# A change to a kernel

A Trainium2 kernel in Tile. Each change is traced through the code before it is run; then its result is given, and at the end why.

## The inputs

From the reference program:

~~~python
D_MODEL = 1024
BATCH = 1
SEQ = 512
DEPTH = 1
DEC_BATCH = 1
DEC_SEQ = 256
PAST_LEN = 128
RWKV_HEADS = 8
RWKV_HEAD_DIM = 64
RWKV_WIDTH = RWKV_HEADS * RWKV_HEAD_DIM
DECAY_LORA = 64
ICLR_LORA = 64
GATE_LORA = 128
RET_HEADS = 4
RET_HEAD_DIM = 128
RET_WIDTH = RET_HEADS * RET_HEAD_DIM
RET_CHUNK = 128
ROPE_BASE = 10000.0
D_FF = 2816
RWKV_COLS = 3 * RWKV_WIDTH + DECAY_LORA + ICLR_LORA + GATE_LORA
RET_COLS = 4 * RET_WIDTH
IN_COLS = RWKV_COLS + RET_COLS + 2 * D_MODEL
ALPHA = (2.0 * DEPTH) ** 0.25
BETA = (8.0 * DEPTH) ** -0.25
LN_EPS = 1e-5
RWKV_GN_EPS = 64e-5
RET_GN_EPS = 1e-6
F32 = jnp.float32
kernel_name = 'hybrid_rwkv7_retention_macaron_encoder'
_first_inputs = setup_inputs
_narrow_inputs = setup_inputs
~~~

The reference program's inputs, by name, type and shape:

~~~text
x_prompt: float32 [1, 512, 1024]
x_sample: float32 [1, 256, 1024]
ffn1_up: float32 [1, 1024, 5632]
ffn1_down: float32 [1, 2816, 1024]
ln1_g: float32 [1, 1024]
ln1_b: float32 [1, 1024]
w_in: float32 [1, 1024, 5888]
shift_prev: float32 [1, 1792]
shift_next: float32 [1, 1792]
rwkv_w0: float32 [1, 2, 512]
rwkv_w2: float32 [1, 2, 64, 512]
rwkv_a0: float32 [1, 2, 512]
rwkv_a2: float32 [1, 2, 64, 512]
rwkv_g2: float32 [1, 128, 512]
rwkv_k_k: float32 [1, 512]
rwkv_k_a: float32 [1, 512]
rwkv_r_k: float32 [1, 8, 64]
rwkv_lnx_g: float32 [1, 512]
rwkv_lnx_b: float32 [1, 512]
w_branch_a: float32 [1, 512, 1024]
w_branch_b: float32 [1, 512, 1024]
w_out: float32 [1, 1024, 1024]
ln2_g: float32 [1, 1024]
ln2_b: float32 [1, 1024]
ffn2_up: float32 [1, 1024, 5632]
ffn2_down: float32 [1, 2816, 1024]
ln3_g: float32 [1, 1024]
ln3_b: float32 [1, 1024]
~~~

## The kernel

This version passes the check below.

~~~python
from contextlib import ExitStack
import numpy as np
import concourse.bass as bass
import concourse.tile as tile
from concourse import mybir
F32 = mybir.dt.float32
F32R = mybir.dt.float32r
BF16 = mybir.dt.bfloat16
AF = mybir.ActivationFunctionType
ALU = mybir.AluOpType
AX = mybir.AxisListType
PSUM = bass.MemoryType.PSUM
DRAM = bass.MemoryType.DRAM
P = 128
D = 1024
KT = D // P
TP, TS = 512, 256
T = TP + TS
SEGS = ((0, TP), (TP, T))
FF = 2816
NF = FF // P
W = 512
NFT = W // P
NH = 64
C = 64
NC = T // C
RH = 4
ALPHA = 2.0 ** 0.25
LN_EPS = 1e-5
KAPPA = float(np.exp(-0.5))
RET_OFF = 384
RET_W = RET_OFF + TP
V_LN = {1: 0, 2: 16, 3: 32}
V_SP, V_SN, V_W0, V_A0 = 48, 62, 76, 84
V_KK, V_KA, V_RK, V_LG, V_LB = 92, 96, 100, 104, 108
NV = 112
class Builder:
    def __init__(self, ctx, tc, I, O, dbg=None):
        self.tc, self.nc, self.I, self.O, self.dbg = tc, tc.nc, I, O, dbg or {}
        self.const = ctx.enter_context(tc.tile_pool(name="const", bufs=1))
        self.wp = ctx.enter_context(tc.tile_pool(name="wp", bufs=2))
        self.xp = ctx.enter_context(tc.tile_pool(name="xp", bufs=8))
        self.dram = ctx.enter_context(tc.tile_pool(name="dr", bufs=1, space=DRAM))
        self.bp = None
        self.n = 0
    def nm(self, s):
        self.n += 1
        return f"{s}{self.n}"
    def psum(self, ctx, **bufs):
        self.pb = bufs
        self.ps = ctx.enter_context(self.tc.tile_pool(name=self.nm("ps"), bufs=1, space=PSUM))
    def pool(self, ctx, name, bufs):
        return ctx.enter_context(self.tc.tile_pool(name=self.nm(name), bufs=bufs))
    def b3(self, s, pool=None):
        return (pool or self.bp).tile([P, T], F32, tag="b3", name=self.nm(s))
    def mmps(self):
        return self.ps.tile([P, T], F32, tag="mm", name=self.nm("mm"), bufs=self.pb["mm"])
    def bank(self, tag="pc"):
        return self.ps.tile([P, 512], F32, tag=tag, name=self.nm(tag), bufs=self.pb[tag])
    def small(self, w, x):
        out = []
        for a, b in SEGS:
            ps = self.bank()[:, :b - a]
            self.nc.tensor.matmul(ps, w, x[:, a:b], start=True, stop=True)
            out.append((a, b, ps))
        return out
    def dump(self, key, ap, dst=None):
        if key in self.dbg:
            self.nc.sync.dma_start(self.dbg[key] if dst is None else dst(self.dbg[key]), ap)
    def load(self, name, shape, pool=None):
        t = (pool or self.const).tile(shape, F32, name=self.nm(name))
        self.nc.sync.dma_start(t, self.I[name])
        return t
    def consts(self):
        nc = self.nc
        self.vec = vec = self.load("vec", [P, NV])
        self.eps = self.const.tile([P, 4], F32, name="eps")
        for i, v in enumerate((4 * LN_EPS, LN_EPS, 64e-5, 1e-6)):
            nc.vector.memset(self.eps[:, i:i + 1], v)
        self.ones = self.const.tile([P, P], F32, name="ones")
        nc.vector.memset(self.ones, 1.0 / D)
        self.onesd = self.const.tile([P, P], F32, name="onesd")
        nc.vector.memset(self.onesd, 1.0 / P)
        self.ident = self.load("ident", [P, P])
        self.bones = self.load("bones", [P, P])
        self.bmean = self.const.tile([P, P], F32, name="bmean")
        nc.scalar.mul(self.bmean, self.bones, 1.0 / NH)
        self.mask = self.load("mask", [P, 1, 2, C])
        self.flip = self.load("flip", [C, C])
        self.vm = self.const.tile([P, 14], F32, name="vm")
        nc.vector.tensor_tensor(out=self.vm, in0=vec[:, V_SP:V_SP + 14], in1=vec[:, V_SN:V_SN + 14], op=ALU.add)
        nc.vector.tensor_scalar(self.vm, self.vm, -1.0, 1.0, ALU.mult, ALU.add)
        self.ka1 = self.const.tile([P, 4], F32, name="ka1")
        nc.vector.tensor_scalar(self.ka1, vec[:, V_KA:V_KA + 4], -1.0, 1.0, ALU.mult, ALU.add)
        self.ka2 = self.const.tile([P, 4], F32, name="ka2")
        nc.vector.tensor_scalar(self.ka2, self.ka1, 2.0, None, ALU.mult)
    def vcol(self, i):
        return self.vec[:, i:i + 1]
    def wtile(self, src, dims):
        nc = self.nc
        n = dims[0] * dims[1]
        raw = self.wp.tile([P, D], F32, tag="wr", name=self.nm("wr"))[:, :n]
        hi = self.wp.tile([P, D], F32R, tag="wh", name=self.nm("wh"))[:, :n]
        lo = self.wp.tile([P, D], F32R, tag="wl", name=self.nm("wl"))[:, :n]
        nc.sync.dma_start(raw.rearrange("p (a b) -> p a b", b=dims[1]), src)
        nc.scalar.copy(hi, raw)
        nc.vector.tensor_tensor(out=lo, in0=raw, in1=hi.bitcast(F32), op=ALU.subtract)
        return tuple(t.rearrange("p (a b) -> p a b", b=dims[1]) for t in (hi, lo))
    def split(self, src, hi, lo):
        self.nc.scalar.copy(hi, src)
        self.nc.vector.tensor_tensor(out=lo, in0=src, in1=hi.bitcast(F32), op=ALU.subtract)
    def mm3(self, ps, wt, xs, segs=SEGS):
        wh, wl = wt
        n = len(xs)
        for k, (xh, xl) in enumerate(xs):
            for i, (w, x) in enumerate(((wh, xh), (wh, xl), (wl, xh))):
                for a, b in segs:
                    o = ps[a, b] if isinstance(ps, dict) else ps[:, a:b]
                    self.nc.tensor.matmul(o, w[:, k], x[:, a:b], start=(k == 0 and i == 0),
                                          stop=(k == n - 1 and i == 2))
    def mmf(self, ps, w, x, segs=SEGS):
        for a, b in segs:
            self.nc.tensor.matmul(ps[:, a:b], w, x[:, a:b], start=True, stop=True)
    def proj(self, i):
        ps = self.mmps()
        self.mm3(ps, self.wtile(self.I["w_in"][i], (KT, P)), self.xs)
        return ps
    def xpair(self):
        h = self.xp.tile([P, T], F32R, tag="xh", name=self.nm("xh"))
        l = self.xp.tile([P, T], F32R, tag="xl", name=self.nm("xl"))
        return h, l
    def rsqrt(self, p, eps, o, t):
        nc = self.nc
        nc.scalar.activation(o, p, AF.Ln, bias=eps)
        nc.scalar.activation(o, o, AF.Exp, scale=-0.5)
        nc.vector.tensor_tensor(out=t, in0=o, in1=o, op=ALU.mult)
        nc.vector.scalar_tensor_tensor(out=t, in0=p, scalar=eps, in1=t, op0=ALU.add, op1=ALU.mult)
        nc.vector.scalar_tensor_tensor(out=o, in0=t, scalar=3.0, in1=o, op0=ALU.subtract, op1=ALU.mult)
    def layer_norm(self, pool, z, idx, eps_i, xs, seg, out=None):
        nc = self.nc
        g0 = V_LN[idx]
        a, b = seg
        n = b - a
        t2 = lambda s: pool.tile([P, TP], F32, tag="ln" + s, name=self.nm("ln"))[:, :n]
        acc, rs, tmp = t2("a"), t2("r"), t2("t")
        nc.vector.tensor_tensor(out=acc, in0=z[0][:, a:b], in1=z[1][:, a:b], op=ALU.add)
        for k in range(2, KT):
            nc.vector.tensor_tensor(out=acc, in0=acc, in1=z[k][:, a:b], op=ALU.add)
        mean = self.bank()[:, :n]
        nc.tensor.matmul(mean, self.ones, acc, start=True, stop=True)
        acc2 = t2("a")
        for k in range(KT):
            nc.vector.tensor_tensor(out=z[k][:, a:b], in0=z[k][:, a:b], in1=mean, op=ALU.subtract)
            dst = t2("s") if k else acc2
            nc.scalar.activation(dst, z[k][:, a:b], AF.Square)
            if k:
                nc.vector.tensor_tensor(out=acc2, in0=acc2, in1=dst, op=ALU.add)
        var = self.bank()[:, :n]
        nc.tensor.matmul(var, self.ones, acc2, start=True, stop=True)
        self.rsqrt(var, self.eps[:, eps_i:eps_i + 1], rs, tmp)
        for k in range(KT):
            zk = z[k][:, a:b]
            nc.vector.scalar_tensor_tensor(out=zk, in0=zk, scalar=-0.5, in1=rs, op0=ALU.mult, op1=ALU.mult)
            nc.scalar.activation(zk, zk, AF.Identity, bias=self.vcol(g0 + 8 + k), scale=self.vcol(g0 + k))
            if xs is not None:
                self.split(zk, xs[k][0][:, a:b], xs[k][1][:, a:b])
            if out is not None:
                nc.sync.dma_start(out[:, k, a:b], zk)
    def ffn(self, z, xs, up, down, after):
        nc = self.nc
        chunks, j = [], 0
        for n in (8, 7, 7):
            chunks.append(list(range(j, j + n)))
            j += n
        with ExitStack() as ctx:
            hp = self.pool(ctx, "hp", 9)
            hs = {}
            def do_up(j):
                pg = self.mmps()
                self.mm3(pg, self.wtile(up[j, :, 0], (KT, P)), xs)
                s = self.b3("s")
                nc.scalar.activation(s, pg, AF.Silu)
                pu = self.mmps()
                self.mm3(pu, self.wtile(up[j, :, 1], (KT, P)), xs)
                nc.vector.tensor_tensor(out=s, in0=s, in1=pu, op=ALU.mult)
                h = hp.tile([P, T], F32R, tag="hh", name=self.nm("hh"))
                l = hp.tile([P, T], F32R, tag="hl", name=self.nm("hl"))
                self.split(s, h, l)
                hs[j] = (h, l)
            def do_down(ci, segs=SEGS):
                ch = chunks[ci]
                a, b = segs[0][0], segs[-1][1]
                for n in range(KT):
                    ps = self.mmps()
                    self.mm3(ps, self.wtile(down[n, :, ch[0]:ch[-1] + 1], (len(ch), P)), [hs[j] for j in ch], segs)
                    if ci == 0:
                        nc.vector.scalar_tensor_tensor(out=z[n], in0=z[n], scalar=2.0 * ALPHA, in1=ps,
                                                       op0=ALU.mult, op1=ALU.add)
                    else:
                        nc.vector.tensor_tensor(out=z[n][:, a:b], in0=z[n][:, a:b], in1=ps[:, a:b], op=ALU.add)
            for ci, ch in enumerate(chunks):
                for q, j in enumerate(ch):
                    do_up(j)
                    if q == 0 and ci:
                        do_down(ci - 1)
            for seg in SEGS:
                do_down(len(chunks) - 1, (seg,))
                after(seg)
    def rope(self, ps, hi, lo):
        nc = self.nc
        sw, t = self.b3("sw", self.rb), self.b3("rt", self.rb)
        nc.scalar.copy(sw[0:NH], ps[NH:P])
        nc.scalar.copy(sw[NH:P], ps[0:NH])
        for a, b in SEGS:
            nc.vector.tensor_tensor(out=t[:, a:b], in0=ps[:, a:b], in1=self.cos[:, :b - a], op=ALU.mult)
            nc.vector.tensor_tensor(out=sw[:, a:b], in0=sw[:, a:b], in1=self.sin[:, :b - a], op=ALU.mult)
        nc.vector.tensor_tensor(out=t, in0=t, in1=sw, op=ALU.add)
        self.split(t, hi, lo)
    def ret_pools(self, ctx):
        rp = self.rp = self.pool(ctx, "rp", 1)
        self.rb = self.pool(ctx, "rb", 3)
        self.cos = self.load("cos", [P, TP], rp)
        self.sin = self.load("sin", [P, TP], rp)
    def ret_values(self, hp):
        nc, I, rp = self.nc, self.I, self.rp
        vh = rp.tile([P, 6, 256], F32R, tag="vh", name=self.nm("vh"))
        vl = rp.tile([P, 6, 256], F32R, tag="vl", name=self.nm("vl"))
        pv = []
        ws = []
        for kh in range(2):
            i = 22 + 2 * hp
            src = I["w_in"][i:i + 2, :, 4 * kh:4 * kh + 4].rearrange("w p k c -> p w k c")
            raw = self.wp.tile([P, 2, 4, P], F32, tag="wr", name=self.nm("wr"))
            wh = self.wp.tile([P, 2, 4, P], F32R, tag="wh", name=self.nm("wh"))
            wl = self.wp.tile([P, 2, 4, P], F32R, tag="wl", name=self.nm("wl"))
            for w in range(2):
                nc.sync.dma_start(raw[:, w], src[:, w])
            self.split(raw, wh, wl)
            ws.append((wh, wl))
        for tt in range(6):
            if tt % 3 == 0:
                pv.append(self.mmps())
            dst = pv[tt // 3][:, (tt % 3) * 256:(tt % 3) * 256 + 256]
            ts = slice(tt * P, tt * P + P)
            for k in range(KT):
                xh, xl = self.xs[k]
                wh, wl = ws[k // 4]
                for q, (x, w) in enumerate(((xh, wh), (xh, wl), (xl, wh))):
                    nc.tensor.matmul(dst, x[:, ts], w[:, :, k % 4], start=(k == 0 and q == 0),
                                     stop=(k == KT - 1 and q == 2))
            if tt % 3 < 2:
                continue
            g = tt // 3
            v = self.b3("v", self.rb)
            nc.scalar.copy(v, pv[g])
            mu = rp.tile([P, 6, 1], F32, tag="mu", name=self.nm("mu"))
            v3 = v.rearrange("p (a e) -> p a e", e=P)
            nc.vector.tensor_reduce(out=mu, in_=v3, op=ALU.add, axis=AX.X)
            nc.vector.tensor_scalar(mu, mu, 1.0 / P, None, ALU.mult)
            nc.vector.tensor_tensor(out=v3, in0=v3, in1=mu.to_broadcast([P, 6, P]), op=ALU.subtract)
            sl = slice(3 * g, 3 * g + 3)
            self.split(v.rearrange("p (a e) -> p a e", e=256), vh[:, sl], vl[:, sl])
        self.rv = (vh, vl)
        yield
    def ret_seq(self, yd):
        nc, I, rp = self.nc, self.I, self.rp
        for h in range(RH):
            if h % 2 == 0:
                yield from self.ret_values(h // 2)
            hc = slice(h % 2 * P, h % 2 * P + P)
            vh, vl = (t[:, :, hc] for t in self.rv)
            qk = []
            for part in range(2):
                hi = rp.tile([P, T], F32R, tag=f"qh{part}", name=self.nm("qh"))
                lo = rp.tile([P, T], F32R, tag=f"ql{part}", name=self.nm("ql"))
                self.rope(self.proj(14 + 4 * part + h), hi, lo)
                qk.append((hi, lo))
                yield
            (qh, ql), (kh, kl) = qk
            G = rp.tile([P, RET_W], F32, tag="G", name=self.nm("G"))
            nc.sync.dma_start(G, I["ret"][h])
            sh = rp.tile([P, 5 * TP], F32R, tag="sh", name=self.nm("sh"))
            sl = rp.tile([P, 5 * TP], F32R, tag="sl", name=self.nm("sl"))
            at = lambda a, j, n: slice(4 * a + j * n, 4 * a + j * n + n)
            segs = lambda j: [(a, b) for a, b in SEGS if a + j * P < b]
            for j in range(TP // P):
                sp_ = self.mmps()
                for a, b in segs(j):
                    js = slice(a + j * P, a + j * P + P)
                    for q, (k, x) in enumerate(((kh, qh), (kh, ql), (kl, qh))):
                        nc.tensor.matmul(sp_[:, a:b], k[:, js], x[:, a:b], start=(q == 0), stop=(q == 2))
                s = self.b3("s", self.rb)
                g0 = RET_OFF - j * P
                for a, b in segs(j):
                    nc.vector.tensor_tensor(out=s[:, a:b], in0=sp_[:, a:b], in1=G[:, g0:g0 + b - a], op=ALU.mult)
                for a, b in segs(j):
                    sj = at(a, j, b - a)
                    self.split(s[:, a:b], sh[:, sj], sl[:, sj])
                yield
            gs = self.b3("gs", self.rb)
            nc.scalar.activation(gs, self.proj(26 + h), AF.Silu)
            op = self.mmps()
            for a, b in SEGS:
                nj = (b - a) // P
                for j in range(nj):
                    for q, (v, x) in enumerate(((vh, sh), (vh, sl), (vl, sh))):
                        nc.tensor.matmul(op[:, a:b], v[:, a // P + j], x[:, at(a, j, b - a)], start=(j == 0 and q == 0),
                                         stop=(j == nj - 1 and q == 2))
            rs, sq = self.b3("ors", self.rb), self.b3("osq", self.rb)
            nc.scalar.activation(sq, op, AF.Square)
            nc.vector.tensor_tensor(out=gs, in0=op, in1=gs, op=ALU.mult)
            for a, b, var in self.small(self.onesd, sq):
                self.rsqrt(var, self.eps[:, 3:4], rs[:, a:b], sq[:, a:b])
            nc.vector.scalar_tensor_tensor(out=rs, in0=gs, scalar=-0.5, in1=rs, op0=ALU.mult, op1=ALU.mult)
            nc.sync.dma_start(yd[h], rs)
            self.dump("yb", rs, lambda d: d[:, h])
            yield
    def shift(self, i, o):
        nc = self.nc
        ps = self.proj(i)
        nc.scalar.activation(o, ps, AF.Copy, scale=self.vm[:, i:i + 1])
        for a, b in SEGS:
            nc.vector.scalar_tensor_tensor(out=o[:, a + 1:b], in0=ps[:, a:b - 1], scalar=self.vcol(V_SP + i),
                                           in1=o[:, a + 1:b], op0=ALU.mult, op1=ALU.add)
            nc.vector.scalar_tensor_tensor(out=o[:, a:b - 1], in0=ps[:, a + 1:b], scalar=self.vcol(V_SN + i),
                                           in1=o[:, a:b - 1], op0=ALU.mult, op1=ALU.add)
        return o
    def prep(self, fill):
        nc = self.nc
        dt = lambda n, w: self.dram.tile([n, P, w], F32, name=self.nm("dd"))
        self.ard, self.kbd, self.vrd, self.ydd = dt(8, 2 * T), dt(8, 2 * T), dt(8, T), dt(8, T)
        self.bvd, self.ggd = dt(4, T), dt(4, T)
        self.pcs = self.const.tile([P, 2 * NFT, NC, 1], F32, name="pcs")
        pp = self.pp
        if True:
            lo = self.load("lora", [P, 2, W], pp)
            g2 = self.load("g2", [P, W], pp)
            self.reset = pp.tile([P, NC, C], BF16, name="reset")
            nc.vector.memset(self.reset, 1.0)
            nc.vector.memset(self.reset[:, :, 0:1], 0.0)
            lt = pp.tile([P, T], F32, name="lt")
            u = self.shift(12, self.t3("t"))
            nc.scalar.activation(lt[0:64], u[0:64], AF.Tanh)
            nc.scalar.copy(lt[64:P], u[64:P])
            sg = self.shift(13, self.t3("r"))
            nc.scalar.activation(sg, sg, AF.Sigmoid)
            for f in range(NFT):
                g = self.t3("e1")
                for a, b, ps in self.small(g2[:, f * P:f * P + P], sg):
                    nc.scalar.copy(g[:, a:b], ps)
                nc.sync.dma_start(self.ggd[f], g)
            for f in range(NFT):
                self.prep_f(f, lt, lo[:, :, f * P:f * P + P], fill)
            while fill():
                pass
    def t3(self, tag):
        bufs = {"k": 2, "r": 2, "e1": 2, "a": 3, "vc": 2}.get(tag, 1)
        return self.pp.tile([P, T], F32, tag=tag, name=self.nm(tag), bufs=bufs)
    def prep_f(self, f, lt, lo, fill):
        nc, pp = self.nc, self.pp
        ch = lambda t: t.rearrange("p (c t) -> p c t", t=C)
        k = self.shift(4 + f, self.t3("k"))
        fill()
        kk, t, m = self.t3("kk"), self.t3("t"), self.t3("m")
        nc.scalar.activation(kk, k, AF.Copy, scale=self.vcol(V_KK + f))
        nc.scalar.activation(t, kk, AF.Square)
        for a, b, ss in self.small(self.bones, t):
            nc.vector.tensor_scalar(m[:, a:b], ss, 1e-24, 65536.0, ALU.max, ALU.mult)
        nc.scalar.activation(t, m, AF.Ln)
        nc.scalar.activation(t, t, AF.Exp, scale=-0.5)
        nc.vector.tensor_tensor(out=m, in0=m, in1=t, op=ALU.mult)
        nc.vector.tensor_tensor(out=m, in0=m, in1=t, op=ALU.mult)
        nc.vector.scalar_tensor_tensor(out=t, in0=m, scalar=3.0, in1=t, op0=ALU.subtract, op1=ALU.mult)
        nc.vector.scalar_tensor_tensor(out=kk, in0=kk, scalar=-128.0, in1=t, op0=ALU.mult, op1=ALU.mult)
        r = self.shift(f, self.t3("r"))
        fill()
        aa = []
        for d in range(2):
            u = 2 * f + d
            rev = (lambda t: t[:, ::-1]) if d else (lambda t: t)
            e2, e1 = self.t3("e2"), self.t3("e1")
            for p, q, zw in self.small(lo[0:64, d], lt[0:64]):
                nc.scalar.activation(e1[:, p:q], zw, AF.Sigmoid, bias=self.vcol(V_W0 + 4 * d + f))
            a = self.t3("a")
            for p, q, za in self.small(lo[64:P, d], lt[64:P]):
                nc.scalar.activation(a[:, p:q], za, AF.Sigmoid, bias=self.vcol(V_A0 + 4 * d + f))
            nc.vector.tensor_tensor_scan(e2, self.reset.rearrange("p c t -> p (c t)"), rev(e1), 0.0, ALU.mult, ALU.add)
            nc.scalar.activation(e1, e2, AF.Exp, scale=-KAPPA)
            nc.scalar.activation(e2, e2, AF.Exp, scale=KAPPA)
            aa.append(a)
            fill()
            ar = pp.tile([P, NC, 2, C], F32, tag="ar", name=self.nm("ar"))
            kb = pp.tile([P, NC, 2, C], F32, tag="kb", name=self.nm("kb"))
            e1c, e2c, kkc = ch(e1), ch(e2), ch(rev(kk))
            nc.scalar.copy(self.pcs[:, u], e1c[:, :, C - 1:C])
            nc.scalar.copy(ar[:, :, 1, 0:1], kkc[:, :, 0:1])
            nc.vector.tensor_tensor(out=ar[:, :, 1, 1:C], in0=kkc[:, :, 1:C], in1=e1c[:, :, 0:C - 1], op=ALU.mult)
            nc.vector.tensor_tensor(out=ar[:, :, 0], in0=ch(rev(r)), in1=e1c, op=ALU.mult)
            kt, bt, ac = kb[:, :, 0], kb[:, :, 1], ch(rev(a))
            nc.scalar.activation(kt, ac, AF.Identity, bias=self.ka1[:, f:f + 1], scale=self.vcol(V_KA + f))
            nc.vector.tensor_tensor(out=kt, in0=kt, in1=ch(rev(k)), op=ALU.mult)
            nc.vector.tensor_tensor(out=kt, in0=kt, in1=e2c, op=ALU.mult)
            nc.vector.tensor_tensor(out=bt, in0=ac, in1=kkc, op=ALU.mult)
            nc.vector.scalar_tensor_tensor(out=bt, in0=bt, scalar=-1.0, in1=e2c, op0=ALU.mult, op1=ALU.mult)
            nc.sync.dma_start(self.ard[u], ar.rearrange("p c a t -> p (c a t)"))
            nc.sync.dma_start(self.kbd[u], kb.rearrange("p c a t -> p (c a t)"))
            fill()
        v = self.shift(8 + f, self.t3("v"))
        fill()
        vc = self.t3("vc")
        for a, b, vmean in self.small(self.bmean, v):
            nc.vector.tensor_tensor(out=vc[:, a:b], in0=v[:, a:b], in1=vmean, op=ALU.subtract)
        nc.sync.dma_start(self.vrd[2 * f], vc)
        fill()
        vr = self.t3("vc")
        nc.scalar.copy(vr, vc[:, ::-1])
        nc.sync.dma_start(self.vrd[2 * f + 1], vr)
        q = aa[0]
        nc.vector.tensor_tensor(out=q, in0=q, in1=aa[1], op=ALU.add)
        nc.scalar.activation(q, q, AF.Identity, bias=self.ka2[:, f:f + 1], scale=self.vcol(V_KA + f))
        nc.vector.tensor_tensor(out=q, in0=q, in1=k, op=ALU.mult)
        nc.vector.scalar_tensor_tensor(out=q, in0=q, scalar=self.vcol(V_RK + f), in1=r, op0=ALU.mult, op1=ALU.mult)
        for a, b, bon in self.small(self.bones, q):
            nc.vector.tensor_tensor(out=v[:, a:b], in0=v[:, a:b], in1=bon, op=ALU.mult)
        nc.sync.dma_start(self.bvd[f], v)
    def gate(self, i, gd):
        t = self.sp.tile([P, T], F32, tag="gt", name=self.nm("gt"))
        wt = self.wtile(self.I["w_in"][30 + i], (KT, P))
        ps = {(a, b): self.bank("m1")[:, :b - a] for a, b in SEGS}
        self.mm3(ps, wt, self.xs)
        for (a, b), p in ps.items():
            self.nc.scalar.activation(t[:, a:b], p, AF.Sigmoid)
        self.nc.sync.dma_start(gd[i], t)
    def scan(self, gd):
        nc = self.nc
        with ExitStack() as ctx:
            self.sp = sp = self.pool(ctx, "sp", 2)
            self.sbd = {}
            for d in range(2):
                for q in range(2):
                    t = sp.tile([P, P], F32, name=self.nm("sbd"), bufs=1)
                    nc.gpsimd.memset(t, 0.0)
                    self.sbd[d, q] = t
            for u in range(2 * NFT):
                self.unit(u)
            for i in range(2 * KT):
                self.gate(i, gd)
    def unit(self, u):
        nc, sp = self.nc, self.sp
        d = u % 2
        flat = lambda t: t.rearrange("p a t -> p (a t)")
        ar = sp.tile([P, NC, 2, C], F32, tag="ar", name=self.nm("ar"), bufs=3)
        kb = sp.tile([P, NC, 2, C], F32, tag="kb", name=self.nm("kb"), bufs=1)
        vr = sp.tile([P, T], F32, tag="vr", name=self.nm("vr"), bufs=1)
        nc.sync.dma_start(kb.rearrange("p c a t -> p (c a t)"), self.kbd[u])
        nc.sync.dma_start(ar.rearrange("p c a t -> p (c a t)"), self.ard[u])
        nc.sync.dma_start(vr, self.vrd[u])
        sc = sp.tile([P, NC, 2, 3, C], F32, tag="sc", name=self.nm("sc"), bufs=3)
        vu = sp.tile([P, NC, 2, C], F32, tag="vu", name=self.nm("vu"), bufs=3)
        for g in range(3):
            cs = slice(4 * g, 4 * g + 4)
            pb = [self.bank().rearrange("p (c a s) -> p c a s", a=2, s=C) for _ in range(2)]
            for i in range(4):
                c = 4 * g + i
                for h in range(2):
                    hs = slice(64 * h, 64 * h + 64)
                    nc.tensor.matmul(flat(pb[h][:, i]), flat(kb[hs, c]), flat(ar[hs, c]), start=True, stop=True)
            for h in range(2):
                nc.vector.tensor_tensor(out=sc[:, cs, h, 0:3:2], in0=pb[h], in1=self.mask.to_broadcast([P, 4, 2, C]),
                                        op=ALU.mult)
        x = self.invert_load(sc)
        for g in range(3):
            cs = slice(4 * g, 4 * g + 4)
            pt = self.bank().rearrange("p (c h s) -> p c h s", h=2, s=C)
            for i in range(4):
                nc.tensor.transpose(flat(pt[:, i]), flat(kb[:, 4 * g + i]), self.ident)
            nc.scalar.copy(sc[:, cs, :, 1], pt)
            pt = self.bank().rearrange("p (c s) -> p c s", s=P)
            for i in range(2):
                c0 = (4 * g + 2 * i) * C
                nc.tensor.transpose(pt[:, i], vr[:, c0:c0 + P], self.ident)
            for e in range(2):
                nc.scalar.copy(vu[0:64, 4 * g + e:4 * g + 4:2].rearrange("p c h t -> p c (h t)"),
                               pt[64 * e:64 * e + 64, 0:2])
            pw = self.bank().rearrange("p (c h s) -> p c h s", h=2, s=C)
            for i in range(4):
                c = 4 * g + i
                for h in range(2):
                    nc.tensor.matmul(pw[64:P, i, h], sc[0:64, c, h, 2], vu[0:64, c, h], start=True, stop=True)
            nc.scalar.copy(vu[64:P, cs], pw[64:P])
        self.invert(d, sc, x)
        for i in range(8):
            for q in range(2):
                c0, n = ((4, 8), (0, 4))[q] if d else ((0, 8), (8, 4))[q]
                if i < n:
                    self.step(d, q, i, c0 + i, i == n - 1, ar, sc, vu, self.pcs[:, u])
        yt = sp.tile([P, T], F32, tag="yt", name=self.nm("yt"), bufs=1)
        for a, b in SEGS:
            py = self.bank(f"st{d}")[:, :b - a]
            for c in range(a // C, b // C):
                cd = NC - 1 - c if d else c
                nc.tensor.transpose(py[:, c * C - a:c * C + C - a], flat(ar[0:64, cd]),
                                    self.flip if d else self.ident[0:64, 0:64])
            nc.scalar.copy(yt[:, a:b], py)
        nc.sync.dma_start(self.ydd[u], yt)
    def invert_load(self, sc):
        nc, sp = self.nc, self.sp
        d1 = self.dram.tile([2, 24, 32, 32], F32, name=self.nm("d1"))
        x = sp.tile([48, 32, 32], F32, tag="x", name=self.nm("x"))
        blk = [sc[64 + 32 * i:96 + 32 * i, :, :, 2, 32 * i:32 * i + 32].rearrange("p c h t -> p (c h) t")
               for i in range(2)]
        for i in range(2):
            nc.gpsimd.dma_start(d1[i].rearrange("b r c -> r b c"), blk[i])
        nc.gpsimd.dma_start(x, d1.rearrange("i b r c -> (i b) r c"))
        return x, blk
    def invert(self, d, sc, xb):
        nc, sp = self.nc, self.sp
        x, blk = xb
        d2 = self.dram.tile([2, 24, 32, 32], F32, name=self.nm("d2"))
        tm = sp.tile([48, 240], F32, tag="xt", name=self.nm("xt"), bufs=1)
        for t in range(30, 0, -1):
            n = 31 - t
            tv = tm[:, :t * n].rearrange("p (a b) -> p a b", b=n)
            nc.gpsimd.tensor_tensor(out=tv, in0=x[:, 0:t, t:t + 1].to_broadcast([48, t, n]),
                                    in1=x[:, t:t + 1, t + 1:].to_broadcast([48, t, n]), op=ALU.mult)
            nc.gpsimd.tensor_tensor(out=x[:, 0:t, t + 1:], in0=x[:, 0:t, t + 1:], in1=tv, op=ALU.add)
        nc.gpsimd.memset(x.rearrange("p a b -> p (a b)")[:, ::33], 1.0)
        nc.gpsimd.dma_start(d2.rearrange("i b r c -> (i b) r c"), x)
        for i in range(2):
            nc.gpsimd.dma_start(blk[i], d2[i].rearrange("b r c -> r b c"))
        xt = sp.tile([P, 24, 32], F32, tag="xtr", name=self.nm("xtr"), bufs=1)
        sc2 = sc.rearrange("p c h a t -> p (c h) a t")[:, :, 2]
        nc.vector.transpose(out=xt[64:96], in_=sc2[64:96, :, 0:32])
        for lo, hi in ((0, 16), (16, 24)):
            pq = self.bank(f"st{d}").rearrange("p (b s) -> p b s", s=32)
            for b in range(lo, hi):
                nc.tensor.matmul(pq[96:P, b - lo], sc2[64:96, b, 32:64], xt[64:96, b], start=True, stop=True)
            nc.vector.tensor_copy(xt[96:P, lo:hi], pq[96:P, :hi - lo])
            pq = self.bank(f"st{d}").rearrange("p (b s) -> p b s", s=32)
            for b in range(lo, hi):
                nc.tensor.matmul(pq[64:96, b - lo], xt[96:P, b], sc2[96:P, b, 32:64], start=True, stop=True)
            nc.vector.tensor_copy(sc2[64:96, lo:hi, 32:64], pq[64:96, :hi - lo])
    def step(self, d, s, i, c, last, ar, sc, vu, pc):
        nc, sp = self.nc, self.sp
        flat = lambda t: t.rearrange("p a t -> p (a t)")
        y = flat(ar[0:64, c])
        S = self.sbd[d, s]
        st = self.bank(f"st{d}")
        pw, pu, ps = st[:, 0:128], st[64:P, 128:256], st[:, 256:384]
        w = vu[64:P, c]
        if i:
            nc.tensor.matmul(pw, flat(ar[:, c]), S, start=True, stop=True)
            wt = sp.tile([P, 2, C], F32, tag=f"wt{d}{s}", name=self.nm("wt"), bufs=1)
            nc.vector.tensor_tensor(out=flat(wt[64:P]), in0=pw[64:P], in1=flat(w), op=ALU.add)
            nc.scalar.copy(y, pw[0:64])
            w = wt[64:P]
            sd = sp.tile([P, P], F32, tag=f"sd{d}{s}", name=self.nm("sd"), bufs=1)
            nc.scalar.activation(sd, S, AF.Copy, scale=pc[:, c])
        for h in range(2):
            nc.tensor.matmul(pu[:, 64 * h:64 * h + 64], sc[64:P, c, h, 2], w[:, h], start=True, stop=True)
        nc.vector.tensor_copy(flat(vu[64:P, c]), pu)
        for h in range(2):
            nc.tensor.matmul(ps[:, 64 * h:64 * h + 64], flat(sc[:, c, h, 0:2]), vu[:, c, h], start=True, stop=True)
        if not last:
            for h in range(2):
                hs = slice(64 * h, 64 * h + 64)
                if i:
                    nc.vector.scalar_tensor_tensor(out=S[hs, hs], in0=ps[64:P, hs], scalar=pc[hs, c],
                                                   in1=sd[hs, hs], op0=ALU.mult, op1=ALU.add)
                else:
                    nc.vector.tensor_scalar(S[hs, hs], ps[64:P, hs], pc[hs, c], None, ALU.mult)
        if i:
            nc.vector.tensor_tensor(out=y, in0=ps[0:64], in1=y, op=ALU.add)
        else:
            nc.scalar.copy(y, ps[0:64])
    def branch(self, raws, pool):
        out = []
        for raw in raws:
            h = pool.tile([P, T], F32R, tag="yh", name=self.nm("yh"))
            l = pool.tile([P, T], F32R, tag="yl", name=self.nm("yl"))
            self.split(raw, h, l)
            out.append((h, l))
        return out
    def load_b3(self, src):
        t = self.b3("ld")
        self.nc.sync.dma_start(t, src)
        return t
    def finish(self, f):
        nc = self.nc
        y, y1 = self.load_b3(self.ydd[2 * f]), self.load_b3(self.ydd[2 * f + 1])
        bv, g = self.load_b3(self.bvd[f]), self.load_b3(self.ggd[f])
        nc.vector.tensor_tensor(out=y, in0=y, in1=y1, op=ALU.add)
        sq, rs = y1, self.b3("yrs")
        nc.scalar.activation(sq, y, AF.Square)
        for a, b, var in self.small(self.bmean, sq):
            self.rsqrt(var, self.eps[:, 2:3], rs[:, a:b], sq[:, a:b])
        nc.vector.scalar_tensor_tensor(out=y, in0=y, scalar=-0.5, in1=rs, op0=ALU.mult, op1=ALU.mult)
        nc.scalar.activation(y, y, AF.Identity, bias=self.vcol(V_LB + f), scale=self.vcol(V_LG + f))
        nc.vector.tensor_tensor(out=y, in0=y, in1=bv, op=ALU.add)
        nc.vector.tensor_tensor(out=y, in0=y, in1=g, op=ALU.mult)
        self.dump("ya", y, lambda dd: dd[:, f])
        return y
    def merge(self, zp, yb, gd):
        nc, I = self.nc, self.I
        with ExitStack() as ctx0:
            mp = self.pool(ctx0, "mp", 8)
            ms = []
            with ExitStack() as ctx:
                self.bp = self.pool(ctx, "b3", 11)
                yp = self.pool(ctx, "yp", 4)
                m = [self.b3("m", zp) for _ in range(KT)]
                for part, (w, g0) in enumerate((("w_b", KT), ("w_a", 0))):
                    if part:
                        ys = self.branch((self.finish(f) for f in range(NFT)), yp)
                    else:
                        ys = self.branch((self.load_b3(yb[h]) for h in range(RH)), yp)
                    for n in range(KT):
                        s = self.load_b3(gd[g0 + n])
                        ps = self.mmps()
                        self.mm3(ps, self.wtile(I[w][n], (4, P)), ys)
                        if part:
                            nc.vector.tensor_tensor(out=s, in0=s, in1=ps, op=ALU.mult)
                            nc.vector.tensor_tensor(out=m[n], in0=m[n], in1=s, op=ALU.add)
                            h = mp.tile([P, T], F32R, tag="mh", name=self.nm("mh"))
                            l = mp.tile([P, T], F32R, tag="ml", name=self.nm("ml"))
                            self.split(m[n], h, l)
                            ms.append((h, l))
                            self.dump("mix", m[n], lambda d: d[:, n])
                        else:
                            nc.vector.tensor_tensor(out=m[n], in0=s, in1=ps, op=ALU.mult)
            lp = self.pool(ctx0, "lp", 2)
            z = [self.b3("z", zp) for _ in range(KT)]
            for n in range(KT):
                h, l = self.xs[n]
                nc.scalar.mul(z[n], h.bitcast(F32), ALPHA)
                nc.vector.scalar_tensor_tensor(out=z[n], in0=l.bitcast(F32), scalar=ALPHA, in1=z[n], op0=ALU.mult, op1=ALU.add)
            self.xs = [self.xpair() for _ in range(KT)]
            for seg in SEGS:
                a, b = seg
                for n in range(KT):
                    ps = self.mmps()
                    self.mm3(ps, self.wtile(I["w_out"][n], (KT, P)), ms, (seg,))
                    nc.vector.tensor_tensor(out=z[n][:, a:b], in0=z[n][:, a:b], in1=ps[:, a:b], op=ALU.add)
                self.layer_norm(lp, z, 2, 1, self.xs, seg)
        return z
    def build(self, stages=9):
        nc, I, O = self.nc, self.I, self.O
        yb = self.dram.tile([4, P, T], F32, name="ybd")
        gd = self.dram.tile([2 * KT, P, T], F32, name="gd")
        with ExitStack() as ctx:
            self.psum(ctx, mm=3, pc=2)
            self.first(ctx)
        with ExitStack() as ctx:
            self.psum(ctx, mm=3, pc=2)
            self.pp = self.pool(ctx, "pp", 1)
            self.ret_pools(ctx)
            seq = self.ret_seq(yb)
            self.prep(lambda: next(seq, 0) is None)
        with ExitStack() as ctx:
            self.psum(ctx, m1=2, pc=2, st0=2, st1=2)
            self.scan(gd)
        with ExitStack() as ctx:
            self.psum(ctx, mm=3, pc=2)
            zp = self.pool(ctx, "zp", 8)
            z = self.merge(zp, yb, gd)
            for k in range(KT):
                self.dump("x2", z[k], lambda d: d[:, k])
            self.bp = self.pool(ctx, "b3", 3)
            lp = self.pool(ctx, "lp", 2)
            self.ffn(z, self.xs, I["f2u"], I["f2d"], lambda seg: self.layer_norm(lp, z, 3, 0, None, seg, O["y"]))
    def first(self, ctx):
        nc, I = self.nc, self.I
        zp = self.pool(ctx, "zp", 8)
        self.bp = self.pool(ctx, "b3", 3)
        lp = self.pool(ctx, "lp", 2)
        z = [self.b3("z", zp) for _ in range(KT)]
        xs = [self.xpair() for _ in range(KT)]
        for a, b in SEGS:
            for k in range(KT):
                nc.sync.dma_start(z[k][:, a:b], I["xT"][:, k, a:b])
                self.split(z[k][:, a:b], xs[k][0][:, a:b], xs[k][1][:, a:b])
        self.consts()
        def after(seg):
            if seg[0] == 0:
                self.xs = [self.xpair() for _ in range(KT)]
            self.layer_norm(lp, z, 1, 0, self.xs, seg)
        self.ffn(z, xs, I["f1u"], I["f1d"], after)
        for k in range(KT):
            self.dump("x1", z[k], lambda d: d[:, k])
def tokens_t(a, b):
    x = np.concatenate([a.reshape(TP, D), b.reshape(TS, D)], 0)
    return np.ascontiguousarray(x.T.reshape(KT, P, T).transpose(1, 0, 2))
def host_arrays(inputs):
    g = {k: np.asarray(v) for k, v in inputs.items()}
    A = {}
    A["xT"] = tokens_t(g["x_prompt"], g["x_sample"])
    for n, (u, d) in (("1", ("ffn1_up", "ffn1_down")), ("2", ("ffn2_up", "ffn2_down"))):
        A[f"f{n}u"] = g[u][0].reshape(KT, P, 2, NF, P).transpose(3, 1, 2, 0, 4)
        A[f"f{n}d"] = g[d][0].reshape(NF, P, KT, P).transpose(2, 1, 0, 3)
    w_in = g["w_in"][0]
    cols = np.arange(w_in.shape[1])
    q0 = 3 * W + 256
    for part in range(2):
        for h in range(RH):
            s = q0 + part * W + h * P
            cols[s:s + P] = s + np.concatenate([np.arange(0, P, 2), np.arange(1, P, 2)])
    A["w_in"] = w_in[:, cols].reshape(KT, P, 46, P).transpose(2, 1, 0, 3)
    A["w_a"] = g["w_branch_a"][0].reshape(4, P, KT, P).transpose(2, 1, 0, 3)
    A["w_b"] = g["w_branch_b"][0].reshape(4, P, KT, P).transpose(2, 1, 0, 3)
    A["w_out"] = g["w_out"][0].reshape(KT, P, KT, P).transpose(2, 1, 0, 3)
    rows = [g[k][0].reshape(-1, P) for k in (
        "ln1_g", "ln1_b", "ln2_g", "ln2_b", "ln3_g", "ln3_b", "shift_prev", "shift_next", "rwkv_w0", "rwkv_a0",
        "rwkv_k_k", "rwkv_k_a", "rwkv_r_k", "rwkv_lnx_g", "rwkv_lnx_b")]
    A["vec"] = np.concatenate(rows, 0).T
    A["lora"] = np.concatenate([g["rwkv_w2"][0].transpose(1, 0, 2), g["rwkv_a2"][0].transpose(1, 0, 2)], 0)
    A["g2"] = g["rwkv_g2"][0]
    f32 = np.float32
    A["ident"] = np.eye(P, dtype=f32)
    A["bones"] = np.kron(np.eye(2), np.ones((NH, NH))).astype(f32)
    s = np.arange(C)
    strict = (s[:, None] < s[None, :]).astype(f32)
    incl = (s[:, None] <= s[None, :]).astype(f32)
    A["mask"] = np.tile(np.concatenate([incl, strict], 1), (2, 1)).reshape(P, 1, 2, C)
    A["flip"] = np.ascontiguousarray(np.eye(C, dtype=f32)[::-1])
    angle = np.float32(1.0) / np.power(np.float32(10000.0), np.linspace(0.0, 1.0, NH, dtype=f32))
    theta = (np.arange(TP, dtype=f32)[None, :] * np.concatenate([angle, angle])[:, None]).astype(f32)
    A["cos"] = np.cos(theta).astype(f32)
    A["sin"] = (np.sin(theta) * np.where(np.arange(P) < NH, -1.0, 1.0)[:, None]).astype(f32)
    m = np.arange(RET_W)[None, :] - RET_OFF - np.arange(P)[:, None]
    gam = 1.0 - 2.0 ** (-5.0 - np.arange(RH))
    A["ret"] = np.stack([(gm ** np.abs(m)) * (P ** -0.5) for gm in gam]).astype(f32)
    return {k: np.ascontiguousarray(v) for k, v in A.items()}
_OUTS = {"y": (P, KT, T)}
def kernel(**inputs):
    import concourse.bacc as _bacc
    import concourse.tile as _tile
    from concourse.bass_utils import run_bass_kernel_spmd as _run
    arrays = host_arrays(inputs)
    nc = _bacc.Bacc("TRN2", target_bir_lowering=False, num_devices=1)
    I = {k: nc.dram_tensor(f"in_{k}", v.shape, mybir.dt.from_np(v.dtype), kind="ExternalInput").ap()
         for k, v in arrays.items()}
    O = {k: nc.dram_tensor(f"out_{k}", s, F32, kind="ExternalOutput").ap() for k, s in _OUTS.items()}
    with _tile.TileContext(nc) as tc, ExitStack() as ctx:
        Builder(ctx, tc, I, O).build()
    r = _run(nc, [{f"in_{k}": v for k, v in arrays.items()}], core_ids=[0])
    y = r.results[0]["out_y"].transpose(1, 0, 2).reshape(D, T).T
    return (np.ascontiguousarray(y[:TP]).reshape(1, TP, D), np.ascontiguousarray(y[TP:]).reshape(1, TS, D))
~~~

## The check

Each version is built for the chip and then run in the instruction-level simulator with its race detector on. The run must end, and the outputs must be finite and agree with the reference within bounds. A version can fail by a data race, a semaphore race, a deadlock, NaN or inf, wrong values, a read of memory that it has not written, or a refusal by the build. The simulator fills memory that was never written with NaN and refuses most reads of bytes that still belong to an earlier tile. Tile gives a tile its slot at its first write; tiles of one tag take their slots in the order in which the code first writes them, while other ready work may be reordered; a deadlock over slots is found when the kernel is built. The race detector takes semaphore waits and drains, with what follows from them, as order. Queue order serves between TensorE's matmuls and transposes, except in the row-tile case below; on another engine it does not order a compute instruction's write after an earlier compute instruction's read, whatever the distance. It also counts as data races, when nothing orders them, two engines on one PSUM bank and 32-partition quadrant, reads included; two matmuls from different row tiles of one tiling mode into one bank and quadrant; and two Pool instructions in which different Q7 cores both read or both write the same 16 partitions, the cores being counted from each operand's start partition. A wait on an engine's compute instruction covers its earlier compute instructions. Most reads of SBUF or PSUM bytes last written under another tensor's name are refused, padding included.

## Change 1, to the kernel above

~~~diff
--- before.py
+++ after.py
@@ -441,14 +441,44 @@
                     t = sp.tile([P, P], F32, name=self.nm("sbd"), bufs=1)
                     nc.gpsimd.memset(t, 0.0)
                     self.sbd[d, q] = t
-            for u in range(2 * NFT):
-                self.unit(u)
+            for f in range(NFT):
+                self.pair(f)
             for i in range(2 * KT):
                 self.gate(i, gd)
-    def unit(self, u):
+    def pair(self, f):
+        sp = self.sp
+        us = []
+        for d in range(2):
+            us.append(self.load_unit(2 * f + d))
+        for d in range(2):
+            self.scores(*us[d])
+        x = self.invert_load([t[3] for t in us])
+        for d in range(2):
+            self.outer(*us[d])
+        self.invert(x)
+        for d in range(2):
+            self.join(d, us[d][3])
+        for i in range(8):
+            for d in range(2):
+                ar, _, _, sc, vu = us[d]
+                for q in range(2):
+                    c0, n = ((4, 8), (0, 4))[q] if d else ((0, 8), (8, 4))[q]
+                    if i < n:
+                        self.step(d, q, i, c0 + i, i == n - 1, ar, sc, vu, self.pcs[:, 2 * f + d])
+        for d in range(2):
+            ar = us[d][0]
+            yt = sp.tile([P, T], F32, tag="yt", name=self.nm("yt"), bufs=1)
+            for a, b in SEGS:
+                py = self.bank(f"st{d}")[:, :b - a]
+                for c in range(a // C, b // C):
+                    cd = NC - 1 - c if d else c
+                    self.nc.tensor.transpose(py[:, c * C - a:c * C + C - a],
+                                             ar[0:64, cd].rearrange("p a t -> p (a t)"),
+                                             self.flip if d else self.ident[0:64, 0:64])
+                self.nc.scalar.copy(yt[:, a:b], py)
+            self.nc.sync.dma_start(self.ydd[2 * f + d], yt)
+    def load_unit(self, u):
         nc, sp = self.nc, self.sp
-        d = u % 2
-        flat = lambda t: t.rearrange("p a t -> p (a t)")
         ar = sp.tile([P, NC, 2, C], F32, tag="ar", name=self.nm("ar"), bufs=3)
         kb = sp.tile([P, NC, 2, C], F32, tag="kb", name=self.nm("kb"), bufs=1)
         vr = sp.tile([P, T], F32, tag="vr", name=self.nm("vr"), bufs=1)
@@ -457,6 +487,10 @@
         nc.sync.dma_start(vr, self.vrd[u])
         sc = sp.tile([P, NC, 2, 3, C], F32, tag="sc", name=self.nm("sc"), bufs=3)
         vu = sp.tile([P, NC, 2, C], F32, tag="vu", name=self.nm("vu"), bufs=3)
+        return ar, kb, vr, sc, vu
+    def scores(self, ar, kb, vr, sc, vu):
+        nc = self.nc
+        flat = lambda t: t.rearrange("p a t -> p (a t)")
         for g in range(3):
             cs = slice(4 * g, 4 * g + 4)
             pb = [self.bank().rearrange("p (c a s) -> p c a s", a=2, s=C) for _ in range(2)]
@@ -468,7 +502,9 @@
             for h in range(2):
                 nc.vector.tensor_tensor(out=sc[:, cs, h, 0:3:2], in0=pb[h], in1=self.mask.to_broadcast([P, 4, 2, C]),
                                         op=ALU.mult)
-        x = self.invert_load(sc)
+    def outer(self, ar, kb, vr, sc, vu):
+        nc = self.nc
+        flat = lambda t: t.rearrange("p a t -> p (a t)")
         for g in range(3):
             cs = slice(4 * g, 4 * g + 4)
             pt = self.bank().rearrange("p (c h s) -> p c h s", h=2, s=C)
@@ -488,46 +524,35 @@
                 for h in range(2):
                     nc.tensor.matmul(pw[64:P, i, h], sc[0:64, c, h, 2], vu[0:64, c, h], start=True, stop=True)
             nc.scalar.copy(vu[64:P, cs], pw[64:P])
-        self.invert(d, sc, x)
-        for i in range(8):
-            for q in range(2):
-                c0, n = ((4, 8), (0, 4))[q] if d else ((0, 8), (8, 4))[q]
-                if i < n:
-                    self.step(d, q, i, c0 + i, i == n - 1, ar, sc, vu, self.pcs[:, u])
-        yt = sp.tile([P, T], F32, tag="yt", name=self.nm("yt"), bufs=1)
-        for a, b in SEGS:
-            py = self.bank(f"st{d}")[:, :b - a]
-            for c in range(a // C, b // C):
-                cd = NC - 1 - c if d else c
-                nc.tensor.transpose(py[:, c * C - a:c * C + C - a], flat(ar[0:64, cd]),
-                                    self.flip if d else self.ident[0:64, 0:64])
-            nc.scalar.copy(yt[:, a:b], py)
-        nc.sync.dma_start(self.ydd[u], yt)
-    def invert_load(self, sc):
+    def invert_load(self, scs):
         nc, sp = self.nc, self.sp
-        d1 = self.dram.tile([2, 24, 32, 32], F32, name=self.nm("d1"))
-        x = sp.tile([48, 32, 32], F32, tag="x", name=self.nm("x"))
-        blk = [sc[64 + 32 * i:96 + 32 * i, :, :, 2, 32 * i:32 * i + 32].rearrange("p c h t -> p (c h) t")
-               for i in range(2)]
-        for i in range(2):
-            nc.gpsimd.dma_start(d1[i].rearrange("b r c -> r b c"), blk[i])
-        nc.gpsimd.dma_start(x, d1.rearrange("i b r c -> (i b) r c"))
+        d1 = self.dram.tile([2, 2, 24, 32, 32], F32, name=self.nm("d1"))
+        x = sp.tile([96, 32, 32], F32, tag="x", name=self.nm("x"), bufs=1)
+        blk = [[sc[64 + 32 * i:96 + 32 * i, :, :, 2, 32 * i:32 * i + 32].rearrange("p c h t -> p (c h) t")
+                for i in range(2)] for sc in scs]
+        for u in range(2):
+            for i in range(2):
+                nc.sync.dma_start(d1[u, i].rearrange("b r c -> r b c"), blk[u][i])
+        nc.sync.dma_start(x, d1.rearrange("u i b r c -> (u i b) r c"))
         return x, blk
-    def invert(self, d, sc, xb):
+    def invert(self, xb):
         nc, sp = self.nc, self.sp
         x, blk = xb
-        d2 = self.dram.tile([2, 24, 32, 32], F32, name=self.nm("d2"))
-        tm = sp.tile([48, 240], F32, tag="xt", name=self.nm("xt"), bufs=1)
+        d2 = self.dram.tile([2, 2, 24, 32, 32], F32, name=self.nm("d2"))
+        tm = sp.tile([96, 240], F32, tag="xt", name=self.nm("xt"), bufs=1)
         for t in range(30, 0, -1):
             n = 31 - t
             tv = tm[:, :t * n].rearrange("p (a b) -> p a b", b=n)
-            nc.gpsimd.tensor_tensor(out=tv, in0=x[:, 0:t, t:t + 1].to_broadcast([48, t, n]),
-                                    in1=x[:, t:t + 1, t + 1:].to_broadcast([48, t, n]), op=ALU.mult)
-            nc.gpsimd.tensor_tensor(out=x[:, 0:t, t + 1:], in0=x[:, 0:t, t + 1:], in1=tv, op=ALU.add)
-        nc.gpsimd.memset(x.rearrange("p a b -> p (a b)")[:, ::33], 1.0)
-        nc.gpsimd.dma_start(d2.rearrange("i b r c -> (i b) r c"), x)
-        for i in range(2):
-            nc.gpsimd.dma_start(blk[i], d2[i].rearrange("b r c -> r b c"))
+            nc.vector.tensor_tensor(out=tv, in0=x[:, 0:t, t:t + 1].to_broadcast([96, t, n]),
+                                    in1=x[:, t:t + 1, t + 1:].to_broadcast([96, t, n]), op=ALU.mult)
+            nc.vector.tensor_tensor(out=x[:, 0:t, t + 1:], in0=x[:, 0:t, t + 1:], in1=tv, op=ALU.add)
+        nc.vector.memset(x.rearrange("p a b -> p (a b)")[:, ::33], 1.0)
+        nc.sync.dma_start(d2.rearrange("u i b r c -> (u i b) r c"), x)
+        for u in range(2):
+            for i in range(2):
+                nc.sync.dma_start(blk[u][i], d2[u, i].rearrange("b r c -> r b c"))
+    def join(self, d, sc):
+        nc, sp = self.nc, self.sp
         xt = sp.tile([P, 24, 32], F32, tag="xtr", name=self.nm("xtr"), bufs=1)
         sc2 = sc.rearrange("p c h a t -> p (c h) a t")[:, :, 2]
         nc.vector.transpose(out=xt[64:96], in_=sc2[64:96, :, 0:32])
~~~

### Trace

1. The diff in its order.
- `scan`: the loop over eight `unit(u)` calls becomes four `pair(f)` calls. `gate` calls stay after them.
- `pair`: loads both directions, scores both, one `invert_load`, outer both, one `invert`, join both, interleaved steps, then the `yt` outputs through `st0`/`st1` banks.
- `load_unit`: takes `ar` (bufs 3), `kb` (bufs 1), `vr` (bufs 1), `sc` (bufs 3), `vu` (bufs 3), with DMAs into the first three, and returns them.
- `scores`: the masked products, six `pc` banks per unit (`pc` bufs 2).
- `outer`: the transposes of `kb` and `vr`, the `pw` products, nine `pc` banks per unit.
- `invert_load`: `d1` is now [2, 2, 24, 32, 32], `x` is [96, 32, 32] with bufs 1, DMAs on sync.
- `invert`: `d2` doubled, `tm` [96, 240], elementwise work moved from gpsimd to vector, DMAs on sync.
- `join`: the 32-block combination, previously the tail of `invert`, per direction.

2. Step order and indices. For d = 0, q = 0 gives c0 = 0, n = 8, and q = 1 gives c0 = 8, n = 4. For d = 1, q = 0 gives c = 4..11 and q = 1 gives c = 0..3. The old `unit` used the same table. At i = 0 the first trip runs q = 0 and 1 of d = 0, then of d = 1; at i = 5 only q = 0 of each; at i = 7 `last` is true for q = 0. `self.sbd[d, q]` and the `wt{d}{s}`, `sd{d}{s}` tags differ by direction, so interleaving does not mix states. At i = 0 `S` is only written on its diagonal blocks; the off-diagonal ones are zero from the memset. Values are unchanged here.

3. Does `x` of 96 partitions carry the right blocks? `d1[u, i]` is [24, 32, 32], written from `blk[u][i]`, 32 partitions by 24 by 32. The load regroups (u i b) = 2·2·24 = 96 rows of a contiguous tile, strides uniform at 1024 elements, so the merge is legal. `d2` mirrors it. Each DRAM tile is written whole before its load: for `d1`, four DMAs of 24·1024 elements fill 96·1024. Closed.

4. Is the vector recurrence legal? At t = 30, n = 1: `tv` is [96, 30, 1], inputs `x[:, 0:30, 30:31]` and `x[:, 30:31, 31:]`. At t = 15, n = 16 the product is 240 elements, the full `tm`. At t = 1, n = 30: 30 elements. The maximum t·(31−t) is 15·16 = 240, which fits. Both SBUF inputs start at partition 0, hence one quadrant, which clears the hang condition in the Trainium skill's VectorE page. The add writes in place at identical addresses. `memset` at step 33 touches 0, 33, ..., 1023, 32 diagonal entries. Dependencies between the multiply and the add go through tracked tiles. Closed.

5. Space. `x` falls from two buffers of 4096 B to one, and `tm` keeps 960 B per partition, since more partitions add no bytes per partition. No growth.

6. Rotation of `sc`, `ar`, `vu` with bufs 3. Pair 0 takes slots 0 and 1. Pair 1's first unit takes slot 2, its second waits for pair 0's first unit, whose last accesses are its steps and `yt` transposes. None of those waits on pair 1. Does anything close a cycle? The `st0`/`st1` banks of pair 0 come earlier in code than those of pair 1. That rotation alone does not block.

7. Rotation of `kb` and `vr` with bufs 1. The order of first writes is `nc.sync.dma_start(kb..., self.kbd[0])` for d = 0, then the same for `kbd[1]` for d = 1, both inside the first loop of `pair(0)`. kb(0) is read in `scores(*us[0])` by `flat(kb[hs, c])` and again in `outer(*us[0])` by `nc.tensor.transpose(flat(pt[:, i]), flat(kb[:, 4 * g + i]), self.ident)`. Its last accessor is therefore the g = 2 transpose of `outer` for d = 0, and the single slot is free only after it. So kb(1) cannot be written before outer(0)'s transposes have run. Similarly vr(1) waits for vr(0)'s transposes in outer(0).

8. Can outer(0) be hoisted before scores(1)? That depends on what outer(0) needs. Its transposes need kb(0), `ident`, and a bank `pt = self.bank()`, tag `pc`. The tag order of `pc` in pair 0 is: scores(0) takes tiles 1 to 6, scores(1) takes tiles 7 to 12, outer(0) takes 13 to 21, outer(1) takes 22 to 30. Tiles of one tag are first written in code order, so tile 13, the first `pt` of outer(0), must follow the first write of tiles 7 to 12.
   Tile 7 is first written by `nc.tensor.matmul(flat(pb[h][:, i]), flat(kb[hs, c]), flat(ar[hs, c]), ...)` with kb(1) as operand, which needs the DMA of `kbd[1]` to have landed.

9. Follow the chain with slots. `pc` tiles 1 to 6 rotate through two banks and are freed by the mask multiplies of scores(0). Tile 7 has a free bank, but its writer waits on kb(1). kb(1) waits for kb(0)'s slot. kb(0)'s release waits for the g = 0, 1 and 2 transposes of outer(0). The first of those writes tile 13, behind tile 7 in the same tag. Tile 7 waits for kb(1) again. The cycle is closed: kb(1) → release of kb(0) → `pc` tile 13 → `pc` tile 7 → kb(1).

10. Could another route break it? `bank()` defaults to "pc" in both methods, and the psum call gives `pc=2`, so the two share one rotation. `kb` carries `bufs=1` explicitly, which overrides the pool's 2. In the former `unit`, outer work of unit u preceded the load of kb for unit u + 1, so the release came before the next demand. That ordering is now gone. Nothing is left to chance of timing, and the cycle appears in the first pair.

11. Remaining place: `join`. It reads `sc2[64:96, :, 0:32]` and `sc2[96:P, ...]` after the `blk` store-backs, under the same `sc` tile, so its bytes are written. It also uses `xtr` with one buffer, whose users for d = 0 precede those for d = 1 and wait on nothing from d = 1. No fault found there.

12. Weighing. The arithmetic, layouts and engine choices hold up. The single-slot `kb` held across both units of a pair, with its releasing reads queued behind the other unit's `pc` banks, makes a cycle on every schedule. It should be met when slots are assigned, before any simulated value exists. The forecast is a deadlock over slots.

Verdict before the run: it deadlocks (chance of passing: 3 in 100).

### Result

The version deadlocked.

~~~text
DeadlockException: Deadlock detected!
Tile kb847_7081 (needed by I-7083, InstDMACopy from kernel.py::485) is waiting for a slot of tag 'kb' of pool 'sp836' (bufs=1); all of that tag's slots are held by kb842_7073.
Tile vr848_7082 (needed by I-7085, InstDMACopy from kernel.py::487) is waiting for a slot of tag 'vr' of pool 'sp836' (bufs=1); all of that tag's slots are held by vr843_7074.
Tile ar970_7849 (needed by I-7853, InstDMACopy from kernel.py::486) is waiting for a slot of tag 'ar' of pool 'sp836' (bufs=3); all of that tag's slots are held by ar841_7072, ar846_7080, ar965_7841.
Tile wh1471_11229 (needed by I-11232, InstTensorCopy from kernel.py::106) is waiting for a slot of tag 'wh' of pool 'wp' (bufs=2); all of that tag's slots are held by wh1461_11161, wh1466_11195.
Tile wr1480_11296 (needed by I-11299, InstDMACopy from kernel.py::105) is waiting for a slot of tag 'wr' of pool 'wp' (bufs=2); all of that tag's slots are held by wr1470_11228, wr1475_11262.
If the tiles on a line above must be live at the same time, raise bufs= for their tag or give some of them another tag.
  line 768, in kernel: with _tile.TileContext(nc) as tc, ExitStack() as ctx:
~~~

## Trying a fix

Step 9 found this cycle: kb847, needed by I-7083, waits for kb842 (bufs=1); the wait of vr848, needed by I-7085, for vr843 is a consequence of it. Repair: run `outer` of direction 0 before loading direction 1, without more SBUF. The ar970 line is backlog; the wh1471 and wr1480 lines likely are too.

~~~diff
--- before.py
+++ after.py
@@ -451,9 +451,9 @@
         for d in range(2):
             us.append(self.load_unit(2 * f + d))
-        for d in range(2):
             self.scores(*us[d])
+            if d == 0:
+                self.outer(*us[d])
         x = self.invert_load([t[3] for t in us])
-        for d in range(2):
-            self.outer(*us[d])
+        self.outer(*us[1])
         self.invert(x)
         for d in range(2):
~~~

The `pc` order becomes six score banks, nine outer banks, then the same for direction 1, so the reads that free `kb` and `vr` precede the next demand. `outer` writes index 1 of `sc` and reads partitions 0 to 63 of index 2, apart from the blocks being inverted. No byte of SBUF is added. The remaining risk is a fault in the joint inversion or interleaved steps that the deadlock hid. Chance of passing: 86 in 100.

The patched version passed the check.

The pass confirms that running the first `outer` before the second `load_unit` lets the build finish, and that no race or wrong value was hidden behind the deadlock. For the check it cures the fault, `vr` included, and keeps the joint inversion. It gives up placing the first `outer` after `invert_load`. The reading of the `wh` and `wr` lines stays a guess, and the patched version was not run on a chip.

## Why change 1 failed

The rule is that of the check: Tile gives a slot at a tile's first write, and tiles of one tag are first written in code order. A single slot therefore serves two units only if no read that frees it is queued behind work that needs the second tile. Before the change, each `unit` finished its `kb` and `vr` transposes ahead of the next unit's load.

On a chip. The build stops while the instructions are being ordered, so no program exists and nothing reaches a chip.

The trace in hindsight. Step 11 says too much in one clause: the `xtr` users for d = 0 do wait on d = 1, since they read `sc` after store-backs from the one `x` that `invert_load` fills from both units' `scores`. That wait is not on a later `xtr` tile, so it closes no cycle over `xtr`. Steps 7 to 9 decided the case, and they hold. Their count agrees with the code: 2 banks by 3 groups is 6 per `scores`, and 3 by 3 is 9 per `outer`, so the first `outer` takes tiles 13 to 21.

The message names no `pc` tile, so that link rests on the stated order of first writes within a tag. The pass with only the calls reordered bears it out. Step 6 foresaw the wait of pair 1's second unit for a slot of `ar`; it is a consequence of the cycle. The deadlock left steps 3, 4 and 11 untested. The patched version keeps the lines they examine and passes the check.

To carry over. When a change turns work done unit by unit into phases over two units, list every tile whose tag has fewer slots than the units that now hold one at once and whose last read lies in a later phase; here those are `kb` and `vr`. Then check whether that read, or the PSUM bank it writes, is queued in its tag behind work that needs the tile still waiting for a slot.
